# Gated recurrent layer, three-branch attention layer and two feed-forward layers

A Trainium2 kernel in Tile, and a series of changes to it. Each change is traced through the code, then its result is given.

The kernel carries 256 tokens as two 128-row residual tiles `hres` through a recurrent block, a feed-forward layer, an attention block and a second feed-forward layer. Weights stream in on the SP queue through four `raw` slots, and `Weights.split` turns each into a rounded part `wh` and a remainder `wl`, so that `mm3` builds a near-fp32 product from three matmuls. PSUM is divided into two `mm`, four `acc` and two `tp` banks; the Scalar and Vector engines evacuate them, while Pool does elementwise work in SBUF. In the attention loop each iteration computes scores for one (token tile, group) unit, transposes the probabilities of the unit before it, and multiplies by values for the unit two back. Tile derives the semaphores from tile accesses, and `manual_schedule` keeps written order: on every engine up to `order.close()`, and on SP alone after that.

## The kernel

This version passes the check below.

~~~python
import math
from contextlib import ExitStack
import numpy as np
import concourse.bass as bass
import concourse.tile as tile
from concourse import mybir
from concourse._compat import with_exitstack
F32 = mybir.dt.float32
F32R = mybir.dt.float32r
AF = mybir.ActivationFunctionType
ALU = mybir.AluOpType
AX = mybir.AxisListType
PSUM = bass.MemoryType.PSUM
P = 128
S = 256
D = 1024
KT = D // P
NT = S // P
HD = 64
NH = 16
G = 4
HG = 4
FH = 2816
FC = FH // 256
NCMP = 15
CSTRIDE = 16
CBLK = 32
EPS = 1e-6
NEG = -1e30
STREAM = (
    [1024] * 16 + [1024] * 8
    + [1024] * (6 * FC)
    + [1024] * 8 + [768] * 8 + [608] * 4 + [1024] * 8 + [1024] * 4 + [1024] * 8
    + [1024] * (6 * FC)
)
WT = 1024
KV0 = 24 + 6 * FC
Q0 = KV0 + 8
C0 = Q0 + 12
V0 = C0 + 8
BO0 = V0 + 4
F10 = BO0 + 8
def f32v(ap):
    return ap.bitcast(F32)
class Weights:
    def __init__(self, nc, pool, src, raws, parts):
        self.nc, self.pool, self.src = nc, pool, src
        self.bufs = raws, parts
        self.off = 0
        self.nload = 0
        self.raw = {}
        self.nsplit = 0
        self.parts = {}
        self.gain = {}
    def load(self, upto):
        while self.nload < min(upto, len(STREAM)):
            i = self.nload
            w = STREAM[i]
            t = self.pool.tile([P, WT], F32, tag="raw", name=f"raw{i}", bufs=self.bufs[0])
            self.nc.sync.dma_start(t[:, :w], self.src[self.off:self.off + P * w].rearrange("(p n) -> p n", p=P))
            self.off += P * w
            self.raw[i] = t
            self.nload += 1
    def split(self, upto):
        nc = self.nc
        while self.nsplit < min(upto, len(STREAM)):
            i = self.nsplit
            w = STREAM[i]
            self.load(i + 1)
            t = self.raw.pop(i)
            h = self.pool.tile([P, WT], F32R, tag="wh", name=f"wh{i}", bufs=self.bufs[1])
            lo = self.pool.tile([P, WT], F32R, tag="wl", name=f"wl{i}", bufs=self.bufs[1])
            if i in self.gain:
                g = self.gain[i]
                for k in range(2):
                    c = slice(k * w // 2, (k + 1) * w // 2)
                    nc.scalar.activation(h[:, c], t[:, c], AF.Copy, scale=g[:, k:k + 1])
                for k in range(2):
                    c = slice(k * w // 2, (k + 1) * w // 2)
                    nc.vector.scalar_tensor_tensor(lo[:, c], t[:, c], g[:, k:k + 1], f32v(h[:, c]),
                                                   ALU.mult, ALU.subtract)
            else:
                nc.scalar.copy(h[:, :w], t[:, :w])
                nc.vector.tensor_tensor(lo[:, :w], t[:, :w], f32v(h[:, :w]), ALU.subtract)
            self.parts[i] = (h, lo)
            self.nsplit += 1
            self.load(i + self.bufs[0])
    def get(self, i):
        self.split(i + 1)
        return self.parts[i]
@with_exitstack
def hybrid_trunk(ctx: ExitStack, tc: tile.TileContext, x, wsrc, gatew, gains, vecs, cvec, hvec, rope_c, rope_cc,
                 masks, sel, posT, w2d, out, dbg=None):
    nc = tc.nc
    dbg = dbg or {}
    V, A, T, GP = nc.vector, nc.scalar, nc.tensor, nc.gpsimd
    ctx.enter_context(tc.manual_schedule(engines={mybir.EngineType.SP}))
    order = ExitStack()
    order.enter_context(tc.manual_schedule())
    const = ctx.enter_context(tc.tile_pool(name="const", bufs=1))
    wpool = ctx.enter_context(tc.tile_pool(name="wpool", bufs=1))
    psum = ctx.enter_context(tc.tile_pool(name="psum", bufs=1, space=PSUM))
    work = ctx.enter_context(tc.tile_pool(name="work", bufs=1))
    def bank(tag, name):
        return psum.tile([P, 512], F32, tag=tag, name=name, bufs={"mm": 2, "acc": 4, "tp": 2}[tag])
    def dump(name, ap, dst=None):
        if name in dbg:
            GP.dma_start(dbg[name] if dst is None else dst(dbg[name]), ap)
    def gain(i):
        g = work.tile([P, D], F32, tag="gain", name=f"gain{i}", bufs=1)
        nc.sync.dma_start(g, gains[i:i + 1, :].broadcast_to([P, D]))
        return g
    W = Weights(nc, wpool, wsrc, 4, 8)
    warm = const.tile([P, 1], F32, name="warm")
    V.memset(warm, 0.0)
    A.activation(warm, warm, AF.Exp)
    hres = [const.tile([P, D], F32, name=f"hres{t}") for t in range(NT)]
    for t in range(NT):
        for i in range(2):
            c = slice(i * 512, (i + 1) * 512)
            nc.sync.dma_start(hres[t][:, c], x[t * P:(t + 1) * P, c])
    g0 = gain(0)
    msk = const.tile([P, 128 + 32 + 2], F32, name="msk")
    nc.sync.dma_start(msk, masks[:, 0:162])
    W.load(1)
    vec = const.tile([P, 80], F32, name="vec")
    nc.sync.dma_start(vec, vecs)
    W.load(2)
    ident = msk[:, 0:128]
    mcmp = msk[:, 128:160].rearrange("p (t c) -> p t c", t=NT)
    vcmp = msk[:, 160:162]
    mhalf = const.tile([P, 16], F32, name="mhalf")
    GP.memset(mhalf, -0.5)
    for i in range(8):
        W.gain[KV0 + i] = vec[:, 64 + 2 * (i % 4):66 + 2 * (i % 4)]
    for i in range(12):
        W.gain[Q0 + i] = vec[:, 72 + 2 * (i % 4):74 + 2 * (i % 4)]
    for i in range(4):
        W.gain[V0 + i] = vec[:, 64 + 2 * i:66 + 2 * i]
    def tok(a, k, t):
        return a[:, k, t * P:(t + 1) * P]
    def u_tiles(nm):
        return [work.tile([P, KT, S], F32R, tag=f"u{c}", name=f"u{c}{nm}", bufs=2) for c in "hl"]
    def acc_pair(nm):
        return [bank("acc", f"acc{nm}_{n}") for n in range(2)]
    def residual(t, ps):
        for n in range(2):
            c = slice(n * 512, (n + 1) * 512)
            V.tensor_tensor(hres[t][:, c], hres[t][:, c], ps[n], ALU.add)
    xns = {}
    def norm_stats(t, nm):
        ss = work.tile([P, 4], F32, tag="ss", name=f"ss{nm}", bufs=4)
        xn = work.tile([P, D], F32, tag="xn", name=f"xn{nm}", bufs=2)
        for i in range(2):
            c = slice(i * 512, (i + 1) * 512)
            A.activation(xn[:, c], hres[t][:, c], AF.Square, scale=1.0 / 32.0, accum_out=ss[:, i:i + 1])
        V.tensor_scalar(ss[:, 2:3], ss[:, 0:1], ss[:, 1:2], EPS, ALU.add, ALU.add)
        GP.tensor_tensor(ss[:, 3:4], ss[:, 2:3], mhalf[:, 0:1], ALU.pow)
        xns[nm] = (xn, ss[:, 3:4])
    def norm_scale(t, g, nm):
        xn, rs = xns[nm]
        for i in range(2):
            c = slice(i * 512, (i + 1) * 512)
            if g is None:
                V.tensor_scalar(xn[:, c], hres[t][:, c], rs, None, ALU.mult)
            else:
                V.scalar_tensor_tensor(xn[:, c], hres[t][:, c], rs, g[:, c], ALU.mult, ALU.mult)
    def norm_tr(t, u, nm):
        xn = xns.pop(nm)[0]
        pts = [bank("tp", f"ntp{nm}_{i}") for i in range(2)]
        for i in range(2):
            for j in range(4):
                T.transpose(pts[i][:, j * P:(j + 1) * P], xn[:, (4 * i + j) * P:(4 * i + j + 1) * P], ident)
        for i in range(2):
            pv = pts[i].rearrange("p (k q) -> p k q", k=4)
            uh, ul = (m[:, 4 * i:4 * i + 4, t * P:(t + 1) * P] for m in u)
            A.copy(uh, pv)
            V.tensor_tensor(ul, pv, f32v(uh), ALU.subtract)
    def mm3(ps, ah, al, bh, bl, start, stop):
        T.matmul(ps, ah, bh, start=start, stop=False)
        T.matmul(ps, ah, bl, start=False, stop=False)
        T.matmul(ps, al, bh, start=False, stop=stop)
    ap = ExitStack()
    pa = ap.enter_context(tc.tile_pool(name="pa", bufs=1))
    f = "p k s -> p (k s)"
    uah, ual = u_tiles("a")
    hb = pa.tile([P, 16], F32, name="hb")
    sp = pa.tile([P, 8, 8], F32, name="sp")
    euler = pa.tile([P, 8], F32, name="euler")
    gw = pa.tile([P, 16, P], F32, name="gw")
    X = pa.tile([P, KT, S], F32, name="X")
    TI = pa.tile([P, KT, S], F32, name="TI")
    AA = pa.tile([P, KT, S], F32, name="AA")
    TH = pa.tile([P, KT, S], F32, name="TH")
    yh = pa.tile([P, KT, S], F32R, name="yh")
    yl = pa.tile([P, KT, S], F32R, name="yl")
    GP.memset(euler, math.e)
    nc.sync.dma_start(gw.rearrange("p k j -> p (k j)"), gatew)
    W.load(4)
    lam = vec[:, 56:64]
    ab, e, z, z2, acc, r0, c2, nc2 = (sp[:, i, :] for i in range(8))
    def decay():
        V.tensor_scalar(z, e, 2.0, None, ALU.add)
        V.reciprocal(r0, z)
        V.tensor_tensor(z, e, r0, ALU.mult)
        V.tensor_tensor(z2, z, z, ALU.mult)
        V.tensor_scalar(acc, z2, 1.0 / 17.0, None, ALU.mult)
        for k in (15, 13, 11, 9, 7, 5, 3):
            V.scalar_tensor_tensor(acc, acc, 1.0 / k, z2, ALU.add, ALU.mult)
        V.scalar_tensor_tensor(acc, acc, 1.0, z, ALU.add, ALU.mult)
        V.tensor_scalar(r0, lam, -1.0, 0.0, ALU.mult, ALU.max)
        V.scalar_tensor_tensor(acc, acc, 2.0, r0, ALU.mult, ALU.add)
        V.tensor_scalar(c2, acc, 2.0, None, ALU.mult)
        V.tensor_scalar(nc2, acc, -4.0, None, ALU.mult)
    norm_stats(0, "a0")
    norm_stats(1, "a1")
    V.tensor_scalar(hb, vec[:, 40:56], 0.5, None, ALU.mult)
    V.tensor_scalar(ab, lam, -1.0, None, ALU.mult)
    V.tensor_tensor(ab, ab, lam, ALU.min)
    GP.tensor_tensor(e, euler, ab, ALU.pow)
    norm_scale(0, g0, "a0")
    norm_scale(1, g0, "a1")
    norm_tr(0, (uah, ual), "a0")
    W.split(1)
    norm_tr(1, (uah, ual), "a1")
    decay()
    W.split(3)
    def z_mm(i, tag):
        ps = bank(tag, f"z{i}")[:, :S]
        h, lo = W.get(i)
        for k in range(KT):
            c = slice(k * P, (k + 1) * P)
            T.matmul(ps, h[:, c], uah[:, k, :], start=(k == 0), stop=False)
            T.matmul(ps, h[:, c], ual[:, k, :], start=False, stop=False)
            T.matmul(ps, lo[:, c], uah[:, k, :], start=False, stop=(k == KT - 1))
        return ps
    def conv(j, ps):
        xr = X[:, j, :]
        V.tensor_scalar(xr, ps, vec[:, 24 + j:25 + j], vec[:, 32 + j:33 + j], ALU.mult, ALU.add)
        for s in (1, 2, 3):
            V.scalar_tensor_tensor(xr[:, s:], ps[:, :S - s], vec[:, 8 * (3 - s) + j:8 * (3 - s) + j + 1],
                                   xr[:, s:], ALU.mult, ALU.add)
    def gates(j):
        ps = bank("acc", f"gt{j}").rearrange("p (k s) -> p k s", k=2)
        for k in range(2):
            T.matmul(ps[:, k, :], gw[:, 2 * j + k, :], X[:, j, :], start=True, stop=True)
        tr = pa.tile([P, S], F32, name=f"tr{j}", tag="tr", bufs=2)
        A.activation(tr, ps[:, 0, :], AF.Tanh, bias=hb[:, j:j + 1], scale=0.5)
        A.activation(TI[:, j, :], ps[:, 1, :], AF.Tanh, bias=hb[:, 8 + j:9 + j], scale=0.5)
        A.activation(AA[:, j, :], tr, AF.Exp, bias=nc2[:, j:j + 1], scale=nc2[:, j:j + 1])
        A.activation(TH[:, j, :], tr, AF.Tanh, bias=c2[:, j:j + 1], scale=c2[:, j:j + 1])
    def lru_pre(q):
        s = slice(4 * q, 4 * q + 4)
        xr, ti = X[:, s, :].rearrange(f), TI[:, s, :].rearrange(f)
        V.scalar_tensor_tensor(xr, ti, 1.0, xr, ALU.add, ALU.mult)
    def lru_sqrt():
        for q in range(2):
            th = TH[:, 4 * q:4 * q + 4, :].rearrange(f)
            A.activation(th, th, AF.Sqrt, scale=0.25)
    def lru_scan(q):
        s = slice(4 * q, 4 * q + 4)
        a, th, xr = (m[:, s, :].rearrange(f) for m in (AA, TH, X))
        V.scalar_tensor_tensor(th, a, 1.0, th, ALU.add, ALU.mult)
        V.tensor_tensor(xr, xr, th, ALU.mult)
        V.memset(AA[:, s, 0:1], 0.0)
        V.tensor_tensor_scan(TI[:, s, :].rearrange(f), a, xr, 0.0, ALU.mult, ALU.add)
    for j in range(8):
        ps = z_mm(j, "mm")
        if j:
            gates(j - 1)
        conv(j, ps)
        if j == 5:
            lru_pre(0)
        W.split(j + 4)
    def y_gelu(j):
        yg = pa.tile([P, S], F32, name=f"yg{j}", tag="yg", bufs=4)
        A.activation(yg, zy[j], AF.Gelu_apprx_tanh)
        GP.tensor_tensor(yg, yg, TI[:, j, :], ALU.mult)
        return yg
    def y_split(j, yg):
        A.copy(yh[:, j, :], yg)
        V.tensor_tensor(yl[:, j, :], yg, f32v(yh[:, j, :]), ALU.subtract)
    zy, yg = {}, {}
    for j in range(8):
        zy[j] = z_mm(8 + j, "acc")
        if j == 0:
            gates(7)
            lru_pre(1)
            W.split(12)
            lru_sqrt()
            lru_scan(0)
            W.split(13)
            lru_scan(1)
        if j >= 1:
            yg[j - 1] = y_gelu(j - 1)
            if j >= 2:
                y_split(j - 2, yg[j - 2])
            W.split(13 + j)
    yg[7] = y_gelu(7)
    y_split(6, yg[6])
    y_split(7, yg[7])
    def proj_k(t, base, ah, al, ps, k0, k1):
        for k in range(k0, k1):
            h, lo = W.get(base + k)
            for n in range(2):
                c = slice(n * 512, (n + 1) * 512)
                mm3(ps[n], tok(ah, k, t), tok(al, k, t), h[:, c], lo[:, c], k == 0, k == KT - 1)
    gf0 = gain(1)
    W.split(24)
    u0 = u_tiles("f0")
    pso = [acc_pair(f"ao{t}") for t in range(NT)]
    proj_k(0, 16, yh, yl, pso[0], 0, KT)
    residual(0, pso[0])
    norm_stats(0, "f00")
    norm_scale(0, gf0, "f00")
    proj_k(1, 16, yh, yl, pso[1], 0, 4)
    norm_tr(0, u0, "f00")
    W.split(26)
    proj_k(1, 16, yh, yl, pso[1], 4, KT)
    W.split(28)
    residual(1, pso[1])
    norm_stats(1, "f01")
    W.split(29)
    norm_scale(1, gf0, "f01")
    for t in range(NT):
        dump("h1", hres[t], lambda d: d[t * P:(t + 1) * P, :])
    ap.close()
    order.close()
    def ffn(layer, u, wi, mid, fin):
        fp = ExitStack()
        pf = fp.enter_context(tc.tile_pool(name=f"pf{layer}", bufs=1))
        acc = [None, None]
        hid, hT = {}, {}
        end = wi + 6 * FC
        def in_base(c):
            return wi if c == 0 else wi + 4 + 6 * (c - 1)
        def out_base(c):
            return in_base(c + 1) + 4 if c < FC - 1 else end - 2
        def in_mm(t, c):
            ps = bank("mm", f"f{layer}i{t}_{c}")
            for k in range(KT):
                h, lo = W.get(in_base(c) + k // 2)
                s = slice((k % 2) * 512, (k % 2 + 1) * 512)
                mm3(ps, tok(u[0], k, t), tok(u[1], k, t), h[:, s], lo[:, s], k == 0, k == KT - 1)
            return ps
        def act(t, c, ps):
            th = pf.tile([P, 256], F32, tag="fth", name=f"fth{layer}_{t}_{c}", bufs=2)
            A.activation(th, ps[:, 0:256], AF.Silu)
            hd = pf.tile([P, 256], F32, tag="fhid", name=f"fhid{layer}_{t}_{c}", bufs=2)
            V.tensor_tensor(hd, th, ps[:, 256:512], ALU.mult)
            hid[t, c] = hd
        def tr(t, c):
            pt = bank("tp", f"f{layer}t{t}_{c}")[:, :256]
            hd = hid.pop((t, c))
            for k in range(2):
                T.transpose(pt[:, k * P:(k + 1) * P], hd[:, k * P:(k + 1) * P], ident)
            hh = pf.tile([P, 256], F32R, tag="fhh", name=f"fhh{layer}_{t}_{c}", bufs=3)
            hl = pf.tile([P, 256], F32R, tag="fhl", name=f"fhl{layer}_{t}_{c}", bufs=3)
            A.copy(hh, pt)
            V.tensor_tensor(hl, pt, f32v(hh), ALU.subtract)
            hT[t, c] = (hh, hl)
        def out_mm(t, c):
            if c == 0:
                acc[t] = acc_pair(f"f{layer}_{t}")
            hh, hl = hT.pop((t, c))
            for k in range(2):
                h, lo = W.get(out_base(c) + k)
                q = slice(k * P, (k + 1) * P)
                for n in range(2):
                    s = slice(n * 512, (n + 1) * 512)
                    mm3(acc[t][n], hh[:, q], hl[:, q], h[:, s], lo[:, s],
                        c == 0 and k == 0, c == FC - 1 and k == 1)
        for c in range(FC):
            last = c == FC - 1
            nxt = in_base(c + 1) if not last else end - 2
            ps = in_mm(0, c)
            if c:
                tr(1, c - 1)
            act(0, c, ps)
            W.split(nxt + 2)
            if c == 0:
                mid()
            else:
                out_mm(0, c - 1)
            if last:
                tr(0, c)
            ps = in_mm(1, c)
            if not last:
                W.split(nxt + 4)
            act(1, c, ps)
            if not last:
                tr(0, c)
                W.split(nxt + 6)
            else:
                out_mm(0, c)
                fin(0, acc[0])
            if c:
                out_mm(1, c - 1)
        tr(1, FC - 1)
        out_mm(1, FC - 1)
        fin(1, acc[1])
        fp.close()
    bp = ExitStack()
    pk = bp.enter_context(tc.tile_pool(name="pk", bufs=1))
    b1p = ExitStack()
    pt1 = b1p.enter_context(tc.tile_pool(name="pt1", bufs=1))
    NHV = 8 * HD + 48 + 2 * HD
    hv = pt1.tile([P, NHV], F32, name="hv")
    b1v = pt1.tile([60, 512], F32, name="b1v")
    rp = pt1.tile([P, NT, 2, HD], F32, name="rp")
    rpc = pt1.tile([60, 2, HD], F32, name="rpc")
    selt = pt1.tile([60, G, P], F32, name="selt")
    pos = pt1.tile([P, 2, 16], F32, name="pos")
    w2 = pt1.tile([P, 2, 2, HD], F32, name="w2")
    neg = work.tile([P, D], F32, tag="xn", name="neg", bufs=2)[:, 0:256]
    for dst, src in ((hv, hvec.broadcast_to([P, NHV])), (b1v, cvec.broadcast_to([60, 512])),
                     (rp.rearrange("p t c d -> p (t c d)"), rope_c), (rpc.rearrange("p c d -> p (c d)"), rope_cc),
                     (selt.rearrange("p g d -> p (g d)"), sel), (pos.rearrange("p c d -> p (c d)"), posT),
                     (w2.rearrange("p c k d -> p (c k d)"), w2d), (neg, masks[:, 162:418])):
        GP.dma_start(dst, src)
    gl = [hv[:, i * HD:(i + 1) * HD] for i in range(8)]
    bgate = hv[:, 8 * HD:8 * HD + 48]
    b2v = [hv[:60, 8 * HD + 48 + i * HD:8 * HD + 48 + (i + 1) * HD] for i in range(2)]
    ktab = pt1.tile([P, NT, 2, 2, HD], F32, name="ktab")
    qtab = pt1.tile([P, NT, 2, HD], F32, name="qtab")
    ctab = pt1.tile([60, 2, HD], F32, name="ctab")
    identr = const.tile([P, P], F32R, name="identr")
    negr = const.tile([P, 256], F32R, name="negr")
    def tables():
        GP.tensor_scalar(hv[:, 6 * HD:8 * HD], hv[:, 6 * HD:8 * HD], HD ** -0.5, None, ALU.mult)
        for t in range(NT):
            for c in range(2):
                for br in range(2):
                    GP.tensor_tensor(ktab[:, t, c, br, :], rp[:, t, c, :], gl[1 + br + 3 * c], ALU.mult)
                GP.tensor_tensor(qtab[:, t, c, :], rp[:, t, c, :], gl[6 + c], ALU.mult)
        for c in range(2):
            GP.tensor_tensor(ctab[:, c, :], rpc[:, c, :], gl[3 * c][:60], ALU.mult)
        GP.tensor_copy(identr, ident)
        GP.tensor_copy(negr, neg)
    ukv = u_tiles("kv")
    def fin_f0(t, ps):
        residual(t, ps)
        norm_stats(t, f"kv{t}")
        if t == 1:
            W.split(KV0 + 6)
        norm_scale(t, None, f"kv{t}")
        if t == 0:
            W.split(KV0 + 4)
    def mid_f0():
        norm_tr(1, u0, "f01")
        tables()
    ffn(0, u0, 24, mid_f0, fin_f0)
    for t in range(NT):
        dump("h2", hres[t], lambda d: d[t * P:(t + 1) * P, :])
    kh = pk.tile([P, G, NT, 2, P], F32R, name="kh")
    kl = pk.tile([P, G, NT, 2, P], F32R, name="kl")
    vh = pk.tile([P, NT, 2, G, HD], F32R, name="vh")
    vl = pk.tile([P, NT, 2, G, HD], F32R, name="vl")
    kch = pk.tile([P, G, 16], F32R, name="kch")
    kcl = pk.tile([P, G, 16], F32R, name="kcl")
    vst = pk.tile([P, G, HD], F32R, name="vst")
    gate = [pk.tile([P, 3, NH], F32, name=f"gate{t}") for t in range(NT)]
    rq = [pk.tile([P, 2, NH], F32, name=f"rq{t}") for t in range(NT)]
    p1 = b1p.enter_context(tc.tile_pool(name="p1", bufs=1))
    T2 = p1.tile([P, 2, G, S], F32, name="T2")
    kc = p1.tile([60, HD], F32, name="kc")
    vc = p1.tile([60, HD], F32, name="vc")
    def head_rms(src, st, scr, n, parts=P):
        A.activation(scr, src, AF.Square, scale=1.0 / 8.0)
        V.tensor_reduce(st[:, 0, :], scr, AX.X, ALU.add)
        GP.tensor_scalar(st[:, 0, :], st[:, 0, :], EPS, None, ALU.add)
        GP.tensor_tensor(st[:, 1, :], st[:, 0, :], mhalf[:parts, :n], ALU.pow)
    def proj(t, base, width, nm):
        ps = bank("acc", nm)[:, :width]
        for k in range(KT):
            h, lo = W.get(base + k // 2)
            s = slice((k % 2) * width, (k % 2 + 1) * width)
            mm3(ps, tok(ukv[0], k, t), tok(ukv[1], k, t), h[:, s], lo[:, s], k == 0, k == KT - 1)
        return ps
    def post_c(t, ps):
        cs = work.tile([P, D], F32, tag="xn", name=f"cs{t}", bufs=2)[:, 0:512]
        A.copy(cs, ps)
        return cs
    def tr_c(t, cs):
        for kv in range(2):
            for gp in range(2):
                pt = bank("tp", f"ctp{t}{kv}{gp}")
                for i in range(2):
                    g = 2 * gp + i
                    T.transpose(pt[:64, i * P:(i + 1) * P],
                                cs[:, kv * 256 + g * HD:kv * 256 + (g + 1) * HD], ident)
                pv = pt[:64, :256].rearrange("p (g q) -> p g q", g=2)
                gs = slice(2 * gp, 2 * gp + 2)
                A.copy(T2[0:64, kv, gs, t * P:(t + 1) * P], pv)
                if t == 0:
                    A.copy(T2[64:128, kv, gs, 0:P - 1], pv[:, :, 1:])
                else:
                    A.copy(T2[64:128, kv, gs, P - 1:2 * P - 1], pv)
    def post_k(t, ps):
        pv = ps.rearrange("p (b g d) -> p b g d", b=2, g=G)
        xt = work.tile([P, 2, 2, G, HD], F32, tag="xn", name=f"kn{t}", bufs=2)
        xn, tmp = xt[:, 0], xt[:, 1]
        st = p1.tile([P, 2, 8], F32, tag="stk", name=f"stk{t}", bufs=2)
        head_rms(ps.rearrange("p (h d) -> p h d", d=HD), st, tmp.rearrange("p b g d -> p (b g) d"), 8)
        r = st[:, 1, :].rearrange("p (b g) -> p b g", b=2)[:, :, :, None].to_broadcast([P, 2, G, HD])
        V.tensor_tensor(xn, pv, r, ALU.mult)
        kd = p1.tile([P, 2, G, 2, HD], F32, tag="kd", name=f"kd{t}", bufs=1)
        ct, sn = (ktab[:, t, c, :, None, :].to_broadcast([P, 2, G, HD]) for c in range(2))
        V.tensor_tensor(tmp[..., 0:32], xn[..., 32:64], sn[..., 0:32], ALU.mult)
        V.tensor_tensor(tmp[..., 32:64], xn[..., 0:32], sn[..., 32:64], ALU.mult)
        V.tensor_tensor(xn, xn, ct, ALU.mult)
        GP.tensor_tensor(kd[:, :, :, 0, :], xn, tmp, ALU.add)
        A.copy(kd[:, :, :, 1, :], kd[:, :, :, 0, :])
        return kd
    def tr_k(t, kd):
        for gp in range(2):
            pt = bank("tp", f"ktp{t}{gp}")
            for i in range(2):
                for br in range(2):
                    T.transpose(pt[:, (i * 2 + br) * P:(i * 2 + br + 1) * P],
                                kd[:, br, 2 * gp + i, :, :].rearrange("p a d -> p (a d)"), ident)
            pv = pt.rearrange("p (g b q) -> p g b q", g=2, b=2)
            gs = slice(2 * gp, 2 * gp + 2)
            A.copy(kh[:, gs, t, :, :], pv)
            V.tensor_tensor(kl[:, gs, t, :, :], pv, f32v(kh[:, gs, t, :, :]), ALU.subtract)
    def post_v(t, ps):
        pv = ps.rearrange("p (b g d) -> p b g d", b=2, g=G)
        A.copy(vh[:, t], pv)
        V.tensor_tensor(vl[:, t], pv, f32v(vh[:, t]), ALU.subtract)
    QN = (384, 384, 304)
    QH = (6, 6, 4)
    qT = [work.tile([P, NH, P], F32R, tag=f"u{c}", name=f"qT{c}", bufs=2) for c in "hl"]
    def q_mm(t, n):
        return proj(t, Q0 + 4 * n, QN[n], f"q{t}_{n}")
    def q_post(t, n, ps):
        nh = QH[n]
        pv = ps[:, :nh * HD].rearrange("p (h d) -> p h d", d=HD)
        tmp = p1.tile([P, 6, HD], F32, tag="qt", name=f"qt{t}{n}", bufs=2)[:, :nh]
        xn = p1.tile([P, 6, HD], F32, tag="qx", name=f"qx{t}{n}", bufs=2)[:, :nh]
        qs = p1.tile([P, 6, 2, HD], F32R, tag="qs", name=f"qs{t}{n}", bufs=2)[:, :nh]
        ct, sn = (qtab[:, t, c, None, :].to_broadcast([P, nh, HD]) for c in range(2))
        A.activation(xn, pv, AF.Square, scale=1.0 / 8.0)
        V.tensor_reduce(rq[t][:, 0, 6 * n:6 * n + nh], xn, AX.X, ALU.add)
        V.tensor_tensor(tmp[..., 0:32], pv[..., 32:64], sn[..., 0:32], ALU.mult)
        V.tensor_tensor(tmp[..., 32:64], pv[..., 0:32], sn[..., 32:64], ALU.mult)
        V.tensor_tensor(xn, pv, ct, ALU.mult)
        GP.tensor_tensor(xn, xn, tmp, ALU.add)
        if n == 2:
            gt = gate[t].rearrange("p a h -> p (a h)")
            V.tensor_tensor(gt, ps[:, 256:304], bgate, ALU.add)
            A.activation(gt, gt, AF.Tanh, scale=0.5)
            GP.tensor_scalar(gt, gt, 1.0, 0.5, ALU.add, ALU.mult)
            GP.tensor_scalar(gate[t][:, 0, :], gate[t][:, 0, :], vcmp[:, t:t + 1], None, ALU.mult)
            GP.tensor_scalar(rq[t][:, 0, :], rq[t][:, 0, :], EPS, None, ALU.add)
            GP.tensor_tensor(rq[t][:, 1, :], rq[t][:, 0, :], mhalf, ALU.pow)
        A.copy(qs[:, :, 0, :], xn)
        GP.tensor_tensor(qs[:, :, 1, :], xn, f32v(qs[:, :, 0, :]), ALU.subtract)
        return qs
    def tr_q(t, n, qs):
        for b in range(0, QH[n], 4):
            nb = min(4, QH[n] - b)
            pt = bank("tp", f"qtp{t}{n}{b}")
            for i in range(nb):
                T.transpose(pt.bitcast(F32R)[:, i * P:(i + 1) * P],
                            qs[:, b + i].rearrange("p a d -> p (a d)"), identr)
            A.copy(qT[t][:, 6 * n + b:6 * n + b + nb, :], pt[:, :nb * P].rearrange("p (h q) -> p h q", h=nb))
    def blocks(kv):
        bf = p1.tile([P, 16, 60], F32, tag="kd", name=f"bf{kv}", bufs=1)
        bh = p1.tile([P, 16, 60], F32R, tag="bh", name=f"bh{kv}", bufs=1)
        bl = p1.tile([P, 16, 60], F32R, tag="bl", name=f"bl{kv}", bufs=1)
        for g in range(G):
            for o in range(2):
                src = T2[:, kv, g, 16 * o:16 * o + 240].rearrange("p (c l e) -> p l c e", l=8, e=2)[:, :, :, 0]
                GP.tensor_tensor(bf[:, 8 * o:8 * o + 8, g * 15:(g + 1) * 15], src,
                                 pos[:, kv, 8 * o:8 * o + 8, None].to_broadcast([P, 8, 15]), ALU.add)
        A.copy(bh, bf)
        V.tensor_tensor(bl, bf, f32v(bh), ALU.subtract)
        return bh, bl
    def cmp_mm(kv, b):
        ps = bank("mm", f"cm{kv}")[:60, :256]
        for k in range(16):
            h, lo = W.get(C0 + 4 * kv + k // 4)
            s = slice((k % 4) * 256, (k % 4 + 1) * 256)
            mm3(ps, b[0][:, k, :], b[1][:, k, :], h[:, s], lo[:, s], k == 0, k == 15)
        hx2 = work.tile([P, D], F32, tag="xn", name=f"hx{kv}", bufs=2)
        hx, h2 = hx2[:60, 0:256], hx2[:60, 256:512]
        V.tensor_tensor(hx, ps, b1v[:, kv * 256:(kv + 1) * 256], ALU.add)
        A.activation(h2, hx, AF.Gelu_apprx_tanh)
        return h2
    def cmp_out(kv, h2, dst):
        pt = bank("tp", f"cht{kv}")
        for k in range(2):
            T.transpose(pt[:, k * 64:k * 64 + 60], h2[:, k * P:(k + 1) * P], ident[:60, :60])
        hT = work.tile([P, D], F32, tag="xn", name=f"hT{kv}", bufs=2)[:, 0:128].rearrange("p (k c) -> p k c", k=2)
        A.copy(hT[:, :, 0:60], pt[:, 0:128].rearrange("p (k c) -> p k c", k=2)[:, :, 0:60])
        po = bank("mm", f"co{kv}")[:60, :HD]
        for k in range(2):
            T.matmul(po, hT[:, k, 0:60], w2[:, kv, k, :], start=(k == 0), stop=(k == 1))
        V.tensor_tensor(dst, po, b2v[kv], ALU.add)
    def cmp_k():
        tmp = p1.tile([60, 1, HD], F32, name="kctmp")
        st = p1.tile([60, 2, 1], F32, name="kcst")
        k3 = kc[:, None, :]
        head_rms(k3, st, tmp, 1, 60)
        V.tensor_scalar(kc, kc, st[:, 1, 0:1], None, ALU.mult)
        kcd = p1.tile([60, 2, HD], F32, name="kcd")
        V.tensor_tensor(tmp[:, 0, 0:32], kc[:, 32:64], ctab[:, 1, 0:32], ALU.mult)
        V.tensor_tensor(tmp[:, 0, 32:64], kc[:, 0:32], ctab[:, 1, 32:64], ALU.mult)
        V.tensor_tensor(kc, kc, ctab[:, 0, :], ALU.mult)
        V.tensor_tensor(kcd[:, 0, :], kc, tmp[:, 0, :], ALU.add)
        V.tensor_copy(kcd[:, 1, :], kcd[:, 0, :])
        return kcd
    def cmp_k_tr(kcd):
        pt = bank("tp", "kctp")
        T.transpose(pt[:, 0:60], kcd.rearrange("p a d -> p (a d)"), ident[:60, :60])
        pv = pt[:, 0:60].rearrange("p (g c) -> p g c", g=G)
        A.copy(kch[:, :, 0:15], pv)
        V.tensor_tensor(kcl[:, :, 0:15], pv, f32v(kch[:, :, 0:15]), ALU.subtract)
    def cmp_v():
        pt = bank("tp", "vctp")
        for g in range(G):
            T.matmul(pt[:, g * HD:(g + 1) * HD], selt[:, g, :], vc, start=True, stop=True)
        pv = pt[:, :256].rearrange("p (g d) -> p g d", g=G)
        vt = p1.tile([P, G, HD], F32R, name="vt")
        A.copy(vst[0:64], pv[0:64])
        A.copy(vt[64:128], pv[64:128])
        V.tensor_tensor(vst[64:128], pv[64:128], f32v(vt[64:128]), ALU.subtract)
    zc = work.tile([P, D], F32, tag="xn", name="zc", bufs=2)
    GP.memset(zc[:, 0:64], 0.0)
    for m in (kch, kcl):
        GP.tensor_copy(m, zc[:, 0:64].rearrange("p (g c) -> p g c", g=G))
    norm_tr(0, ukv, "kv0")
    ps = proj(0, KV0, 512, "k0")
    kd0 = post_k(0, ps)
    norm_tr(1, ukv, "kv1")
    W.split(KV0 + 8)
    ps = proj(0, KV0 + 4, 512, "c0")
    cs0 = post_c(0, ps)
    ps = proj(1, KV0, 512, "k1")
    tr_k(0, kd0)
    kd1 = post_k(1, ps)
    W.split(Q0 + 2)
    tr_c(0, cs0)
    ps = proj(1, KV0 + 4, 512, "c1")
    cs1 = post_c(1, ps)
    W.split(Q0 + 6)
    qs = {}
    ps = q_mm(0, 0)
    tr_k(1, kd1)
    qs[0, 0] = q_post(0, 0, ps)
    W.split(Q0 + 8)
    ps = q_mm(1, 0)
    tr_c(1, cs1)
    qs[1, 0] = q_post(1, 0, ps)
    W.split(Q0 + 10)
    b0 = blocks(0)
    ps = q_mm(0, 1)
    tr_q(0, 0, qs[0, 0])
    qs[0, 1] = q_post(0, 1, ps)
    W.split(Q0 + 12)
    ps = q_mm(1, 1)
    tr_q(1, 0, qs[1, 0])
    qs[1, 1] = q_post(1, 1, ps)
    W.split(C0 + 4)
    ps = q_mm(0, 2)
    tr_q(0, 1, qs[0, 1])
    qs[0, 2] = q_post(0, 2, ps)
    W.split(C0 + 5)
    ps = q_mm(1, 2)
    tr_q(1, 1, qs[1, 1])
    qs[1, 2] = q_post(1, 2, ps)
    W.split(C0 + 8)
    h2k = cmp_mm(0, b0)
    b1 = blocks(1)
    tr_q(0, 2, qs[0, 2])
    W.split(V0 + 4)
    h2v = cmp_mm(1, b1)
    tr_q(1, 2, qs[1, 2])
    cmp_out(0, h2k, kc)
    kcd = cmp_k()
    W.split(BO0 + 2)
    ps = proj(0, V0, 512, "v0")
    post_v(0, ps)
    cmp_out(1, h2v, vc)
    cmp_k_tr(kcd)
    W.split(BO0 + 4)
    ps = proj(1, V0, 512, "v1")
    post_v(1, ps)
    cmp_v()
    W.split(BO0 + 8)
    dump("vc", vc)
    b1p.close()
    p2 = bp.enter_context(tc.tile_pool(name="p2", bufs=1))
    oh, ol = u_tiles("o")
    pcs = [p2.tile([P, HG, 4, 32], F32R, name=f"pcs{i}") for i in range(2)]
    zp = work.tile([P, D], F32, tag="xn", name="zp", bufs=2)
    GP.memset(zp[:, 0:512], 0.0)
    for i in range(2):
        GP.tensor_copy(pcs[i].rearrange("p h a c -> p (h a c)"), zp[:, 0:512])
    pct, csb, pp, ptt = {}, {}, {}, {}
    def cmp_scores(t):
        ps = bank("mm", f"cs{t}")[:, :256].rearrange("p (h c) -> p h c", h=NH)
        for h in range(NH):
            T.matmul(ps[:, h, :], qT[t][:, h, :], kch[:, h // HG, :], start=True, stop=False)
            T.matmul(ps[:, h, :], qT[t][:, h, :], kcl[:, h // HG, :], start=False, stop=True)
        s = p2.tile([P, NH, 16], F32, tag="cs", name=f"csb{t}", bufs=2)
        st = p2.tile([P, 2, NH], F32, tag="cst", name=f"cst{t}", bufs=1)
        V.tensor_tensor(s, ps, rq[t][:, 1, :, None].to_broadcast([P, NH, 16]), ALU.mult)
        GP.tensor_tensor(s, s, mcmp[:, t, None, :].to_broadcast([P, NH, 16]), ALU.add)
        V.tensor_reduce(st[:, 0, :], s, AX.X, ALU.max)
        GP.tensor_tensor(s, s, st[:, 0, :, None].to_broadcast([P, NH, 16]), ALU.subtract)
        A.activation(s, s, AF.Exp)
        V.tensor_reduce(st[:, 0, :], s, AX.X, ALU.add)
        V.reciprocal(st[:, 1, :], st[:, 0, :])
        GP.tensor_tensor(st[:, 1, :], st[:, 1, :], gate[t][:, 0, :], ALU.mult)
        GP.tensor_tensor(s, s, st[:, 1, :, None].to_broadcast([P, NH, 16]), ALU.mult)
        csb[t] = s
    def cmp_pack(t, g):
        pc = pcs[g % 2]
        s = csb[t][:, g * HG:(g + 1) * HG, 0:15]
        GP.tensor_copy(pc[:, :, 0, 0:15], s)
        GP.tensor_tensor(pc[:, :, 1, 0:15], s, f32v(pc[:, :, 0, 0:15]), ALU.subtract)
        GP.tensor_copy(pc[:, :, 2:4, 0:15], f32v(pc[:, :, 0:2, 0:15]))
    def cmp_tr(t, g):
        pc = pcs[g % 2]
        pt = bank("tp", f"pct{t}{g}")
        for i in range(HG):
            T.transpose(pt.bitcast(F32R)[:, i * P:(i + 1) * P], pc[:, i].rearrange("p a c -> p (a c)"), identr)
        r = p2.tile([P, 512], F32R, tag="pct", name=f"pcT{t}{g}", bufs=2)
        A.copy(r, pt)
        pct[t, g] = r
    sms = {}
    def scores(t, g, b):
        nk = t + 1
        w = nk * 256
        per = 512 // w
        if b == 0:
            pp[t, g] = p2.tile([P, HG, 2, 2, P], F32, tag="pr", name=f"pr{t}{g}", bufs=2)
            sms[t, g] = p2.tile([P, 3, HG, 2], F32, tag="sm", name=f"sm{t}{g}", bufs=2)
        pr, sm = pp[t, g], sms[t, g]
        ps = bank("acc", f"s{t}{g}{b}")
        h0 = b * per
        hs = slice(h0, h0 + per)
        for i in range(per):
            o = ps[:, i * w:(i + 1) * w]
            q = qT[t][:, g * HG + h0 + i, :]
            T.matmul(o, q, kh[:, g, 0:nk].rearrange("p k b s -> p (k b s)"), start=True, stop=False)
            T.matmul(o, q, kl[:, g, 0:nk].rearrange("p k b s -> p (k b s)"), start=False, stop=False)
            T.matmul(o[:, w - 256:w], identr, negr, start=False, stop=True)
        r = rq[t][:, 1, g * HG + h0:g * HG + h0 + per]
        if nk == 1:
            V.tensor_reduce(sm[:, 0, hs, :], ps.rearrange("p (h b s) -> p h b s", h=per, b=2), AX.X, ALU.max, negate=True)
        else:
            V.tensor_reduce(sm[:, 0, hs, :], ps.rearrange("p (k b s) -> p b k s", k=2, b=2), AX.XY, ALU.max, negate=True)
        V.tensor_tensor(sm[:, 0, hs, :], sm[:, 0, hs, :], r[:, :, None].to_broadcast([P, per, 2]), ALU.mult)
        for i in range(per):
            sv = ps[:, i * w:(i + 1) * w].rearrange("p (k b s) -> p b k s", k=nk, b=2)
            for br in range(2):
                A.activation(pr[:, h0 + i, br, 0:nk, :], sv[:, br], AF.Exp, bias=sm[:, 0, h0 + i, br:br + 1],
                             scale=r[:, i:i + 1], accum_out=sm[:, 1, h0 + i, br:br + 1])
    def soft_scale(t, g, b):
        nk = t + 1
        per = 2 // nk
        hs = slice(b * per, (b + 1) * per)
        pr, sm = pp[t, g], sms[t, g]
        V.reciprocal(sm[:, 2, hs], sm[:, 1, hs])
        V.tensor_tensor(sm[:, 2, hs], sm[:, 2, hs],
                        gate[t][:, 1:3, g * HG + b * per:g * HG + (b + 1) * per].rearrange("p b h -> p h b"), ALU.mult)
        for i in range(per):
            hd = b * per + i
            for br in range(2):
                V.tensor_scalar(pr[:, hd, br, 0:nk, :], pr[:, hd, br, 0:nk, :], sm[:, 2, hd, br:br + 1], None, ALU.mult)
    def tr_p(t, g, i):
        if i == 0:
            ptt[t, g] = [p2.tile([P, 4, 512], F32R, tag=f"pt{c}", name=f"pt{c}{t}{g}", bufs=1) for c in "hl"]
        pr = pp[t, g]
        th, tl = ptt[t, g]
        pt = bank("tp", f"ptp{t}{g}{i}")
        for h in range(HG):
            T.transpose(pt[:, h * P:(h + 1) * P], pr[:, h, i % 2, i // 2, :], ident)
        A.copy(th[:, i], pt)
        V.tensor_tensor(tl[:, i], pt, f32v(th[:, i]), ALU.subtract)
    def pv_mm(t, g):
        th, tl = ptt.pop((t, g))
        po = bank("mm", f"pv{t}{g}")[:64]
        for i in range(2 * (t + 1)):
            mm3(po, vh[:, i // 2, i % 2, g, :], vl[:, i // 2, i % 2, g, :], th[:, i], tl[:, i], i == 0, False)
        T.matmul(po, vst[:, g, :], pct.pop((t, g)), start=False, stop=True)
        ov = po.rearrange("p (j e q) -> p e j q", j=2, e=2)
        k = slice(2 * g, 2 * g + 2)
        q = slice(t * P, (t + 1) * P)
        for e in range(2):
            o = slice(e * 64, (e + 1) * 64)
            A.copy(oh[o, k, q], ov[:, e])
            V.tensor_tensor(ol[o, k, q], ov[:, e], f32v(oh[o, k, q]), ALU.subtract)
    gf1 = gain(4)
    u1 = u_tiles("f1")
    units = [(t, g) for t in range(NT) for g in range(G)]
    n = len(units)
    for i in range(n):
        t, g = units[i]
        sb = 2 * (t + 1)
        pu = units[i - 1] if i else None
        pb = 2 * (pu[0] + 1) if i else 0
        if i >= 2:
            pv_mm(*units[i - 2])
        for b in range(max(sb, pb)):
            if b < sb:
                scores(t, g, b)
            if b < pb:
                tr_p(*pu, b)
            if 1 <= b <= sb:
                soft_scale(t, g, b - 1)
        if sb >= pb:
            soft_scale(t, g, sb - 1)
        if g == 0:
            cmp_scores(t)
        if i:
            cmp_tr(*pu)
        cmp_pack(t, g)
    pso = [acc_pair(f"bo{t}") for t in range(NT)]
    pv_mm(1, 2)
    proj_k(0, BO0, oh, ol, pso[0], 0, 3)
    for b in range(4):
        tr_p(1, 3, b)
    cmp_tr(1, 3)
    proj_k(0, BO0, oh, ol, pso[0], 3, KT)
    pv_mm(1, 3)
    residual(0, pso[0])
    norm_stats(0, "f10")
    norm_scale(0, gf1, "f10")
    proj_k(1, BO0, oh, ol, pso[1], 0, 4)
    norm_tr(0, u1, "f10")
    W.split(F10 + 2)
    proj_k(1, BO0, oh, ol, pso[1], 4, KT)
    W.split(F10 + 4)
    residual(1, pso[1])
    norm_stats(1, "f11")
    W.split(F10 + 5)
    norm_scale(1, gf1, "f11")
    for t in range(NT):
        dump("h3", hres[t], lambda d: d[t * P:(t + 1) * P, :])
    bp.close()
    def fin_f1(t, ps):
        for n in range(2):
            c = slice(n * 512, (n + 1) * 512)
            V.tensor_tensor(hres[t][:, c], hres[t][:, c], ps[n], ALU.add)
            nc.sync.dma_start(out[t * P:(t + 1) * P, c], hres[t][:, c])
    ffn(1, u1, F10, lambda: norm_tr(1, u1, "f11"), fin_f1)
def rope_tables(pos):
    half = HD // 2
    f = np.power(np.float32(10000.0), -np.arange(half, dtype=np.float32) / np.float32(half)).astype(np.float32)
    ang = (pos.astype(np.float32)[:, None] * f[None, :]).astype(np.float32).astype(np.float64)
    c, s = np.cos(ang), np.sin(ang)
    return np.stack([np.concatenate([c, c], 1), np.concatenate([-s, s], 1)], 1).astype(np.float32)
def shape_consts():
    q = np.arange(P)
    ident = np.eye(P, dtype=np.float32)
    neg = np.where(q[None, :] <= q[:, None], np.float32(0), np.float32(NEG)).astype(np.float32)
    tok = np.arange(S)
    last = np.arange(NCMP) * CSTRIDE + CBLK - 1
    mc = np.full((S, 16), NEG, np.float32)
    mc[:, :NCMP][last[None, :] <= tok[:, None]] = 0.0
    valid = (tok >= last[0]).astype(np.float32)
    masks = np.concatenate([ident, mc[:P], mc[P:], valid[:P, None], valid[P:, None], neg, neg], 1)
    rc = rope_tables(tok).reshape(NT, P, 2 * HD).transpose(1, 0, 2).reshape(P, NT * 2 * HD)
    rcc = np.tile(rope_tables(last).reshape(NCMP, 2 * HD), (G, 1))
    sel = np.zeros((60, G, P), np.float32)
    for g in range(G):
        for c in range(NCMP):
            for b in range(4):
                sel[g * NCMP + c, g, b * 32 + c] = 1.0
    return {"masks": np.ascontiguousarray(masks), "rope_c": np.ascontiguousarray(rc),
            "rope_cc": np.ascontiguousarray(rcc), "sel": sel.reshape(60, G * P)}
def pack(i):
    a_in, a_out = i["a_w_in"][0], i["a_w_out"][0]
    parts = []
    def rows(w, n):
        for k in range(0, w.shape[0] // P, n):
            parts.append(w[k * P:(k + n) * P].reshape(n, P, -1).transpose(1, 0, 2).reshape(-1))
    def a_tiles(c0):
        for j in range(8):
            w = a_in[:, c0 + j * P:c0 + (j + 1) * P]
            parts.append(w.reshape(KT, P, P).transpose(1, 0, 2).reshape(-1))
    a_tiles(D)
    a_tiles(0)
    rows(a_out, 1)
    def f_tiles(layer):
        wi, wo = i["f_w_in"][layer], i["f_w_out"][layer]
        def w_in(c):
            rows(np.concatenate([wi[:, c * 256:(c + 1) * 256], wi[:, FH + c * 256:FH + (c + 1) * 256]], 1), 2)
        w_in(0)
        for c in range(FC):
            if c < FC - 1:
                w_in(c + 1)
            rows(wo[c * 256:(c + 1) * 256], 1)
    f_tiles(0)
    kv = i["kv_w"].reshape(D, 6, G * HD)
    kvw = [np.concatenate([kv[:, a], kv[:, b]], 1) for a, b in ((2, 4), (0, 1), (3, 5))]
    rows(kvw[0], 2)
    rows(kvw[1], 2)
    for n0, n1 in ((0, 384), (384, 768), (768, 1072)):
        rows(i["b_w_in"][0][:, n0:n1], 2)
    for c in range(2):
        rows(i["cmp_w1"][c], 4)
    rows(kvw[2], 2)
    rows(i["b_w_out"][0], 1)
    f_tiles(1)
    def swap(v):
        return np.concatenate([v[..., HD // 2:], v[..., :HD // 2]], -1)
    vecs = np.concatenate([i["a_conv_w"][0], i["a_conv_b"], i["a_gate_b"][0], i["a_lambda"], i["kv_norm"][None], i["b_norm"]], 0)
    kn, qn = i["k_norm"], i["q_norm"][0]
    return {
        "x": i["x"].reshape(S, D),
        "wsrc": np.concatenate(parts),
        "gatew": i["a_gate_w"][0].transpose(2, 1, 0, 3).reshape(P, 16 * P),
        "gains": np.stack([i["a_norm"][0], i["f_norm"][0], i["kv_norm"], i["b_norm"][0], i["f_norm"][1]]),
        "vecs": vecs.reshape(10, KT, P).transpose(2, 0, 1).reshape(P, 80),
        "cvec": i["cmp_b1"].reshape(1, 512),
        "hvec": np.concatenate([kn.reshape(-1), swap(kn).reshape(-1), qn, swap(qn), i["b_gate_b"][0],
                                i["cmp_b2"].reshape(-1)]).reshape(1, -1),
        "posT": i["cmp_pos"].reshape(2, 16, P).transpose(2, 0, 1).reshape(P, 32),
        "w2d": i["cmp_w2"].reshape(2, 2, P, HD).transpose(2, 0, 1, 3).reshape(P, 2 * 2 * HD),
        **shape_consts(),
    }
_ARGS = ["x", "wsrc", "gatew", "gains", "vecs", "cvec", "hvec", "rope_c", "rope_cc", "masks", "sel", "posT", "w2d"]
def kernel(**inputs):
    import concourse.bacc as _bacc
    from concourse.bass_utils import run_bass_kernel_spmd as _run
    arrs = pack({k: np.asarray(v) for k, v in inputs.items()})
    nc = _bacc.Bacc("TRN2", target_bir_lowering=False, num_devices=1)
    arrays, args = {}, []
    for name in _ARGS:
        a = np.ascontiguousarray(arrs[name])
        arrays[f"in_{name}_dram"] = a
        args.append(nc.dram_tensor(f"in_{name}_dram", a.shape, mybir.dt.from_np(a.dtype), kind="ExternalInput").ap())
    out = nc.dram_tensor("out_0_dram", (S, D), F32, kind="ExternalOutput").ap()
    with tile.TileContext(nc) as tc:
        hybrid_trunk(tc, *args, out)
    r = _run(nc, [arrays], core_ids=[0])
    return r.results[0]["out_0_dram"].reshape(1, S, D)
~~~

## The check

Each version is built for the chip and then run in the instruction-level simulator with its race detector on. The run must end, and the outputs must be finite and agree with the reference within bounds. A version can fail by a data race (a PSUM bank conflict among them), a semaphore race, a deadlock, NaN or inf, wrong values, a read of memory that it has not written, or a refusal by the build. The simulator fills memory that was never written with NaN and refuses most reads of bytes that still belong to an earlier tile. Tile gives a tile its slot at its first write; tiles of one tag take their slots in the order in which the code first writes them, while other ready work may be reordered; a deadlock over slots is found when the kernel is built.

## Change 1, to the kernel above

~~~diff
--- before.py
+++ after.py
@@ -325,7 +325,6 @@
     for t in range(NT):
         dump("h1", hres[t], lambda d: d[t * P:(t + 1) * P, :])
     ap.close()
-    order.close()
     def ffn(layer, u, wi, mid, fin):
         fp = ExitStack()
         pf = fp.enter_context(tc.tile_pool(name=f"pf{layer}", bufs=1))
@@ -591,7 +590,7 @@
         pt = bank("tp", f"cht{kv}")
         for k in range(2):
             T.transpose(pt[:, k * 64:k * 64 + 60], h2[:, k * P:(k + 1) * P], ident[:60, :60])
-        hT = work.tile([P, D], F32, tag="xn", name=f"hT{kv}", bufs=2)[:, 0:128].rearrange("p (k c) -> p k c", k=2)
+        hT = p1.tile([P, 2, 64], F32, tag="hT", name=f"hT{kv}", bufs=1)
         A.copy(hT[:, :, 0:60], pt[:, 0:128].rearrange("p (k c) -> p k c", k=2)[:, :, 0:60])
         po = bank("mm", f"co{kv}")[:60, :HD]
         for k in range(2):
~~~

The change deletes `order.close()`, so the manual schedule entered through `order` covers the rest of the kernel, and moves `hT` from tag `xn` in `work` to a single-buffer tag in `p1`. Two things are to be checked: whether the context held by `order` may stay open while `ctx` and the tile context exit, and whether every `xn` and `hT` tile gets a free slot in written order.

`order` is a separate `ExitStack`, and the body no longer closes it. `ctx` and the tile context exit only after the last `ffn`, while `p1` opens and closes inside the body, by `b1p.close()`.

Tag `xn` loses two tiles and keeps its two slots. The one `hT` slot is read by the two matmuls of `cmp_out(0, h2k, kc)`, which are written ahead of `cmp_out(1, h2v, vc)`, so the slots close.

The size of `p1` decides. Tiles are padded to 32 bytes per partition. `T2` takes 8,192, `kd` 4,096, `qt` and `qx` 3,072 each, `qs` 6,144, `bh` and `bl` 3,840 each, the small tiles 2,464, and `hT` adds 512: 35,232 bytes. Below it lie `const` 10,816, `wpool` 81,920, `work` 45,184, `pk` 26,752 and `pt1` 13,120, together 177,792. The Trainium skill's SBUF page leaves 208 KiB, 212,992 bytes, so no more than 35,200 remain. `p1` does not fit.

Verdict: the build refuses it.

Result: the version was refused by the build.

~~~text
ValueError: Not enough space for pool "p1" with 34.40625 kb per partition, max_allocated=0 in MemoryType.SB. There was 34.21875 kb per partition left
  Pool allocated at kernel.py:463
  line 938, in kernel: hybrid_trunk(tc, *args, out)
~~~

## Change 2, to the kernel above

This one passes the check and is taken as given; a later change starts from it.

~~~diff
--- before.py
+++ after.py
@@ -94,9 +94,7 @@
     nc = tc.nc
     dbg = dbg or {}
     V, A, T, GP = nc.vector, nc.scalar, nc.tensor, nc.gpsimd
-    ctx.enter_context(tc.manual_schedule(engines={mybir.EngineType.SP}))
-    order = ExitStack()
-    order.enter_context(tc.manual_schedule())
+    ctx.enter_context(tc.manual_schedule())
     const = ctx.enter_context(tc.tile_pool(name="const", bufs=1))
     wpool = ctx.enter_context(tc.tile_pool(name="wpool", bufs=1))
     psum = ctx.enter_context(tc.tile_pool(name="psum", bufs=1, space=PSUM))
@@ -325,7 +323,6 @@
     for t in range(NT):
         dump("h1", hres[t], lambda d: d[t * P:(t + 1) * P, :])
     ap.close()
-    order.close()
     def ffn(layer, u, wi, mid, fin):
         fp = ExitStack()
         pf = fp.enter_context(tc.tile_pool(name=f"pf{layer}", bufs=1))
@@ -625,10 +622,10 @@
         A.copy(vst[0:64], pv[0:64])
         A.copy(vt[64:128], pv[64:128])
         V.tensor_tensor(vst[64:128], pv[64:128], f32v(vt[64:128]), ALU.subtract)
-    zc = work.tile([P, D], F32, tag="xn", name="zc", bufs=2)
-    GP.memset(zc[:, 0:64], 0.0)
-    for m in (kch, kcl):
-        GP.tensor_copy(m, zc[:, 0:64].rearrange("p (g c) -> p g c", g=G))
+    zc = p1.tile([P, 64], F32, name="zc")
+    GP.memset(zc, 0.0)
+    GP.tensor_copy(kch, zc.rearrange("p (g c) -> p g c", g=G))
+    GP.tensor_copy(kcl, zc.rearrange("p (g c) -> p g c", g=G))
     norm_tr(0, ukv, "kv0")
     ps = proj(0, KV0, 512, "k0")
     kd0 = post_k(0, ps)
~~~

## Change 3, to the kernel above

~~~diff
--- before.py
+++ after.py
@@ -94,9 +94,7 @@
     nc = tc.nc
     dbg = dbg or {}
     V, A, T, GP = nc.vector, nc.scalar, nc.tensor, nc.gpsimd
-    ctx.enter_context(tc.manual_schedule(engines={mybir.EngineType.SP}))
-    order = ExitStack()
-    order.enter_context(tc.manual_schedule())
+    ctx.enter_context(tc.manual_schedule())
     const = ctx.enter_context(tc.tile_pool(name="const", bufs=1))
     wpool = ctx.enter_context(tc.tile_pool(name="wpool", bufs=1))
     psum = ctx.enter_context(tc.tile_pool(name="psum", bufs=1, space=PSUM))
@@ -325,7 +323,6 @@
     for t in range(NT):
         dump("h1", hres[t], lambda d: d[t * P:(t + 1) * P, :])
     ap.close()
-    order.close()
     def ffn(layer, u, wi, mid, fin):
         fp = ExitStack()
         pf = fp.enter_context(tc.tile_pool(name=f"pf{layer}", bufs=1))
@@ -802,8 +799,6 @@
         sb = 2 * (t + 1)
         pu = units[i - 1] if i else None
         pb = 2 * (pu[0] + 1) if i else 0
-        if i >= 2:
-            pv_mm(*units[i - 2])
         for b in range(max(sb, pb)):
             if b < sb:
                 scores(t, g, b)
@@ -818,12 +813,14 @@
         if i:
             cmp_tr(*pu)
         cmp_pack(t, g)
+        if i >= 2:
+            pv_mm(*units[i - 2])
     pso = [acc_pair(f"bo{t}") for t in range(NT)]
-    pv_mm(1, 2)
     proj_k(0, BO0, oh, ol, pso[0], 0, 3)
     for b in range(4):
         tr_p(1, 3, b)
     cmp_tr(1, 3)
+    pv_mm(1, 2)
     proj_k(0, BO0, oh, ol, pso[0], 3, KT)
     pv_mm(1, 3)
     residual(0, pso[0])
~~~

The change keeps every engine in written order throughout and moves `pv_mm` for the unit two back to each iteration's end, with `pv_mm(1, 2)` after `cmp_tr(1, 3)`. Two things are to be checked: whether the single `pth` and `ptl` slots are released before `tr_p` first writes the next unit's tiles, and whether `zc` can obtain an `xn` slot ahead of `norm_tr(0, ukv, "kv0")`.

`tr_p` allocates `pth` and `ptl` with `bufs=1`. Iteration 1 writes them for unit (0, 0); their last readers are the matmuls of `pv_mm(0, 0)`, now at the end of iteration 2. In that iteration TensorE, in written order, runs `tr_p(0, 1, 0)` and `tr_p(0, 1, 1)`, each filling one of the two `tp` banks, then `cmp_tr(0, 1)`, then `pv_mm(0, 0)`.

`A.copy(th[:, i], pt)` for (0, 1) waits for the `pth` slot that (0, 0) holds. Until it runs, both `tp` banks stay held. `cmp_tr(0, 1)` needs a third `tp` bank, so TensorE stops there. `pv_mm(0, 0)`, which alone releases `pth`, is behind it on the same engine. The circle is closed, and the Scalar engine's later weight splits stop with it.

`zc` holds: its memset waits on Pool for the slot of `kv0`, and the eight TensorE transposes of `norm_tr(0, ukv, "kv0")` need nothing from Pool after that memset. The deadlock over `pth` and `tp` stands.

Verdict: it deadlocks.

Result: the version deadlocked.

~~~text
DeadlockException: Deadlock detected!
Tile raw134_4549 (needed by I-4550, InstDMACopy from kernel.py::60) is waiting for a slot of tag 'raw' of pool 'wpool' (bufs=4); all of that tag's slots are held by raw130_3576, raw131_3582, raw132_3588, raw133_4543.
Tile pct01_3816 (needed by I-3817, InstMatmult from kernel.py::725) is waiting for a slot of tag 'tp' of pool 'psum' (bufs=2); all of that tag's slots are held by ptp010_3777, ptp011_3797.
Tile pth01_3775 (needed by I-3782, InstTensorCopy from kernel.py::778) is waiting for a slot of tag 'pth' of pool 'p2' (bufs=1); all of that tag's slots are held by pth00_3709.
If the tiles on a line above must be live at the same time, raise bufs= for their tag or give some of them another tag.
  line 935, in kernel: with tile.TileContext(nc) as tc:
~~~

## Change 4, to the kernel above

~~~diff
--- before.py
+++ after.py
@@ -94,9 +94,7 @@
     nc = tc.nc
     dbg = dbg or {}
     V, A, T, GP = nc.vector, nc.scalar, nc.tensor, nc.gpsimd
-    ctx.enter_context(tc.manual_schedule(engines={mybir.EngineType.SP}))
-    order = ExitStack()
-    order.enter_context(tc.manual_schedule())
+    ctx.enter_context(tc.manual_schedule())
     const = ctx.enter_context(tc.tile_pool(name="const", bufs=1))
     wpool = ctx.enter_context(tc.tile_pool(name="wpool", bufs=1))
     psum = ctx.enter_context(tc.tile_pool(name="psum", bufs=1, space=PSUM))
@@ -325,7 +323,6 @@
     for t in range(NT):
         dump("h1", hres[t], lambda d: d[t * P:(t + 1) * P, :])
     ap.close()
-    order.close()
     def ffn(layer, u, wi, mid, fin):
         fp = ExitStack()
         pf = fp.enter_context(tc.tile_pool(name=f"pf{layer}", bufs=1))
@@ -802,8 +799,6 @@
         sb = 2 * (t + 1)
         pu = units[i - 1] if i else None
         pb = 2 * (pu[0] + 1) if i else 0
-        if i >= 2:
-            pv_mm(*units[i - 2])
         for b in range(max(sb, pb)):
             if b < sb:
                 scores(t, g, b)
@@ -818,8 +813,9 @@
         if i:
             cmp_tr(*pu)
         cmp_pack(t, g)
+        if i >= 2:
+            pv_mm(*units[i - 2])
     pso = [acc_pair(f"bo{t}") for t in range(NT)]
-    pv_mm(1, 2)
     proj_k(0, BO0, oh, ol, pso[0], 0, 3)
     for b in range(4):
         tr_p(1, 3, b)
~~~

The change keeps every engine in written order throughout, moves `pv_mm(*units[i - 2])` to the end of each iteration, and deletes the `pv_mm(1, 2)` call. Two things are to be checked: whether every slice of `oh` and `ol` that `proj_k` reads has been written, and whether the single `pth` and `ptl` slots are free when `tr_p` first writes a new unit's tiles.

`units` has eight entries, and the loop calls `pv_mm` for `units[0]` to `units[5]`. The only call after it is `pv_mm(1, 3)`, so unit (1, 2) has none, and `oh[:, 4:6, 128:256]` and the same slice of `ol` have no writer. `proj_k(1, BO0, oh, ol, pso[1], 4, KT)` reads them at `k` 4 and 5. That is a fault, but one met when the program runs; slot waits are resolved earlier, while the kernel is built.

`pth` and `ptl` have one slot each, held after iteration 1 by unit (0, 0) until `pv_mm(0, 0)` reads them. Apart from its `scores`, iteration 2 on TensorE is now `tr_p(0, 1, 0)`, `tr_p(0, 1, 1)`, `cmp_tr(0, 1)`, `pv_mm(0, 0)`. The two `tr_p` calls take both `tp` banks. Their `A.copy(th[:, i], pt)` waits for `pth`; `cmp_tr(0, 1)` waits for a `tp` bank; `pv_mm(0, 0)` waits behind `cmp_tr` on an engine in written order. No step can move, so the build finds a deadlock.

Verdict: it deadlocks.

Result: the version deadlocked.

~~~text
DeadlockException: Deadlock detected!
Tile raw134_4531 (needed by I-4532, InstDMACopy from kernel.py::60) is waiting for a slot of tag 'raw' of pool 'wpool' (bufs=4); all of that tag's slots are held by raw130_3576, raw131_3582, raw132_3588, raw133_4525.
Tile pct01_3816 (needed by I-3817, InstMatmult from kernel.py::725) is waiting for a slot of tag 'tp' of pool 'psum' (bufs=2); all of that tag's slots are held by ptp010_3777, ptp011_3797.
Tile pth01_3775 (needed by I-3782, InstTensorCopy from kernel.py::778) is waiting for a slot of tag 'pth' of pool 'p2' (bufs=1); all of that tag's slots are held by pth00_3709.
If the tiles on a line above must be live at the same time, raise bufs= for their tag or give some of them another tag.
  line 934, in kernel: with tile.TileContext(nc) as tc:
~~~

## Change 5, to the kernel above

~~~diff
--- before.py
+++ after.py
@@ -94,9 +94,7 @@
     nc = tc.nc
     dbg = dbg or {}
     V, A, T, GP = nc.vector, nc.scalar, nc.tensor, nc.gpsimd
-    ctx.enter_context(tc.manual_schedule(engines={mybir.EngineType.SP}))
-    order = ExitStack()
-    order.enter_context(tc.manual_schedule())
+    ctx.enter_context(tc.manual_schedule())
     const = ctx.enter_context(tc.tile_pool(name="const", bufs=1))
     wpool = ctx.enter_context(tc.tile_pool(name="wpool", bufs=1))
     psum = ctx.enter_context(tc.tile_pool(name="psum", bufs=1, space=PSUM))
@@ -325,7 +323,6 @@
     for t in range(NT):
         dump("h1", hres[t], lambda d: d[t * P:(t + 1) * P, :])
     ap.close()
-    order.close()
     def ffn(layer, u, wi, mid, fin):
         fp = ExitStack()
         pf = fp.enter_context(tc.tile_pool(name=f"pf{layer}", bufs=1))
~~~

The change replaces the SP-only manual schedule and the closable `order` scope with one manual schedule over all engines for the whole kernel. Two things are to be checked: whether `zc` can obtain an `xn` slot in written order while `kv0` and `kv1` still await `norm_tr`, and whether `pv_mm` releases the single `pth` and `ptl` slots before `tr_p` writes them again.

`xn` has two slots, held by `kv0` and `kv1` when `GP.memset(zc[:, 0:64], 0.0)` is reached. Pool stops there, but TensorE goes on to `norm_tr(0, ukv, "kv0")`, whose eight transposes read `kv0` as `norm_scale` left it; the Pool `pow` behind that scale is written ahead of the memset. The transposes release one slot and `zc` takes it. Its two Pool copies into `kch` and `kcl` release it again, so the Square that first writes `kn0` gets a slot without waiting for `norm_tr(1, ukv, "kv1")`. Pool waits for TensorE, and the transposes of `kv0` wait for nothing that Pool does from the memset on, so `zc` gets its slot.

In iteration `i`, `pv_mm(*units[i - 2])` precedes every `tr_p(*pu, b)` on TensorE. Its operands `th`, `tl` and `pct` were written in iteration `i - 1`, so its matmuls run and free `pth` and `ptl` before `A.copy(th[:, i], pt)` asks for them. After the loop, `pv_mm(1, 2)` likewise precedes `tr_p(1, 3, b)`. Both single slots turn over.

Verdict: it passes the check.

Result: the version passed the check.

## Change 6, on top of change 2

~~~diff
--- before.py
+++ after.py
@@ -400,16 +400,16 @@
     bp = ExitStack()
     pk = bp.enter_context(tc.tile_pool(name="pk", bufs=1))
     b1p = ExitStack()
-    pt1 = b1p.enter_context(tc.tile_pool(name="pt1", bufs=1))
+    p1 = b1p.enter_context(tc.tile_pool(name="p1", bufs=1))
     NHV = 8 * HD + 48 + 2 * HD
-    hv = pt1.tile([P, NHV], F32, name="hv")
-    b1v = pt1.tile([60, 512], F32, name="b1v")
-    rp = pt1.tile([P, NT, 2, HD], F32, name="rp")
-    rpc = pt1.tile([60, 2, HD], F32, name="rpc")
-    selt = pt1.tile([60, G, P], F32, name="selt")
-    pos = pt1.tile([P, 2, 16], F32, name="pos")
-    w2 = pt1.tile([P, 2, 2, HD], F32, name="w2")
-    neg = work.tile([P, D], F32, tag="xn", name="neg", bufs=2)[:, 0:256]
+    hv = p1.tile([P, NHV], F32, name="hv")
+    b1v = p1.tile([60, 512], F32, name="b1v")
+    rp = p1.tile([P, NT, 2, HD], F32, name="rp")
+    rpc = p1.tile([60, 2, HD], F32, name="rpc")
+    selt = p1.tile([60, G, P], F32, name="selt")
+    pos = p1.tile([P, 2, 16], F32, name="pos")
+    w2 = p1.tile([P, 2, 2, HD], F32, name="w2")
+    neg = p1.tile([P, 256], F32, name="neg")
     for dst, src in ((hv, hvec.broadcast_to([P, NHV])), (b1v, cvec.broadcast_to([60, 512])),
                      (rp.rearrange("p t c d -> p (t c d)"), rope_c), (rpc.rearrange("p c d -> p (c d)"), rope_cc),
                      (selt.rearrange("p g d -> p (g d)"), sel), (pos.rearrange("p c d -> p (c d)"), posT),
@@ -418,9 +418,9 @@
     gl = [hv[:, i * HD:(i + 1) * HD] for i in range(8)]
     bgate = hv[:, 8 * HD:8 * HD + 48]
     b2v = [hv[:60, 8 * HD + 48 + i * HD:8 * HD + 48 + (i + 1) * HD] for i in range(2)]
-    ktab = pt1.tile([P, NT, 2, 2, HD], F32, name="ktab")
-    qtab = pt1.tile([P, NT, 2, HD], F32, name="qtab")
-    ctab = pt1.tile([60, 2, HD], F32, name="ctab")
+    ktab = p1.tile([P, NT, 2, 2, HD], F32, name="ktab")
+    qtab = p1.tile([P, NT, 2, HD], F32, name="qtab")
+    ctab = p1.tile([60, 2, HD], F32, name="ctab")
     identr = const.tile([P, P], F32R, name="identr")
     negr = const.tile([P, 256], F32R, name="negr")
     def tables():
@@ -458,7 +458,6 @@
     vst = pk.tile([P, G, HD], F32R, name="vst")
     gate = [pk.tile([P, 3, NH], F32, name=f"gate{t}") for t in range(NT)]
     rq = [pk.tile([P, 2, NH], F32, name=f"rq{t}") for t in range(NT)]
-    p1 = b1p.enter_context(tc.tile_pool(name="p1", bufs=1))
     T2 = p1.tile([P, 2, G, S], F32, name="T2")
     kc = p1.tile([60, HD], F32, name="kc")
     vc = p1.tile([60, HD], F32, name="vc")
@@ -588,7 +587,7 @@
         pt = bank("tp", f"cht{kv}")
         for k in range(2):
             T.transpose(pt[:, k * 64:k * 64 + 60], h2[:, k * P:(k + 1) * P], ident[:60, :60])
-        hT = work.tile([P, D], F32, tag="xn", name=f"hT{kv}", bufs=2)[:, 0:128].rearrange("p (k c) -> p k c", k=2)
+        hT = p1.tile([P, 2, 64], F32, tag="hT", name=f"hT{kv}", bufs=1)
         A.copy(hT[:, :, 0:60], pt[:, 0:128].rearrange("p (k c) -> p k c", k=2)[:, :, 0:60])
         po = bank("mm", f"co{kv}")[:60, :HD]
         for k in range(2):
@@ -799,8 +798,6 @@
         sb = 2 * (t + 1)
         pu = units[i - 1] if i else None
         pb = 2 * (pu[0] + 1) if i else 0
-        if i >= 2:
-            pv_mm(*units[i - 2])
         for b in range(max(sb, pb)):
             if b < sb:
                 scores(t, g, b)
@@ -815,12 +812,14 @@
         if i:
             cmp_tr(*pu)
         cmp_pack(t, g)
+        if i >= 2:
+            pv_mm(*units[i - 2])
     pso = [acc_pair(f"bo{t}") for t in range(NT)]
-    pv_mm(1, 2)
     proj_k(0, BO0, oh, ol, pso[0], 0, 3)
     for b in range(4):
         tr_p(1, 3, b)
     cmp_tr(1, 3)
+    pv_mm(1, 2)
     proj_k(0, BO0, oh, ol, pso[0], 3, KT)
     pv_mm(1, 3)
     residual(0, pso[0])
~~~

The change merges `pt1` into a `p1` opened before `ffn`, moves `neg` and `hT` there, and places each loop `pv_mm` at the iteration's end and `pv_mm(1, 2)` after `cmp_tr(1, 3)`. Two things are to be checked: whether `p1` and `pf0` fit in SBUF together, and whether the `pth` and `ptl` slots are released before `tr_p` first writes the next unit's tiles.

`p1` is now opened ahead of `ffn` and holds the tiles of both former pools. Padded to 32 bytes per partition, the tiles it already had, `zc` included, take 34,976 bytes, the former `pt1` tiles 13,120, `neg` 1,024 and `hT` 512: 49,632 in all. Beneath it stay `const` 10,816, `wpool` 81,920, `work` 45,184 and `pk` 26,752, together 164,672. The Trainium skill's SBUF page gives 208 KiB per partition, 212,992 bytes, which leaves no more than 48,320. `p1` is over that by itself, before the 10,240 bytes of `pf0` are counted.

The second place is a fault as well. In iteration 2 `tr_p` for (0, 1) fills both `tp` banks, its `A.copy` waits for the single `pth` slot of (0, 0), `cmp_tr(0, 1)` waits for a `tp` bank, and `pv_mm(0, 0)`, which would free `pth`, is behind it in written order.

Slot waits are resolved while the tile context exits. The space of `p1` is settled before that exit, so the refusal over `p1` is met first.

Verdict: the build refuses it.

Result: the version was refused by the build.

~~~text
ValueError: Not enough space for pool "p1" with 48.46875 kb per partition, max_allocated=0 in MemoryType.SB. There was 47.03125 kb per partition left
  Pool allocated at kernel.py:403
  line 935, in kernel: hybrid_trunk(tc, *args, out)
~~~
